# A change to a kernel

A Trainium2 kernel in raw Bass. Each change is traced through the code before it is run; then its result is given, and at the end why.

## The inputs

From the reference program:

~~~python
D_MODEL = 1024
BATCH = 1
SEQ = 512
DEPTH = 1
DEC_BATCH = 8
DEC_SEQ = 8
PAST_LEN = 1024
PAGE_SIZE = 128
POOL_WIDTH = D_MODEL // 2
POOL_WINDOWS = (2, 4, 8, 16)
POOL_GROUPS = len(POOL_WINDOWS)
POOL_GROUP_WIDTH = POOL_WIDTH // POOL_GROUPS
POOL_STATE = max(POOL_WINDOWS) - 1
HEAD_DIM = 64
N_HEADS = (D_MODEL - POOL_WIDTH) // HEAD_DIM
N_KV = 2
REP = N_HEADS // N_KV
NSA_WIDTH = N_HEADS * HEAD_DIM
KV_WIDTH = N_KV * HEAD_DIM
L_CMP = 32
STRIDE = 16
L_SEL = 64
TOP_N = 16
WINDOW = 512
N_BUCKETS = 32
MAX_DIST = 128
D_FF = ((8 * D_MODEL // 3 + 127) // 128) * 128
IN_WIDTH = POOL_WIDTH + NSA_WIDTH + 6 * KV_WIDTH + 3 * N_HEADS
ALPHA = (2.0 * DEPTH) ** 0.25
BETA = (8.0 * DEPTH) ** -0.25
Q_BLOCK = 64
LN_EPS = 1e-5
NEG = -1e30
kernel_name = "hymba_pool_nsa_macaron_decode_step"
~~~

The reference program's inputs, by name, type and shape:

~~~text
x_prompt: float32 [1, 512, 1024]
x_sample: float32 [8, 8, 1024]
c_prompt: float32 [1, 1024]
c_sample: float32 [8, 1024]
cache_k_cmp: float32 [1, 80, 128, 2, 64]
cache_v_cmp: float32 [1, 80, 128, 2, 64]
cache_k_slc: float32 [1, 80, 128, 2, 64]
cache_v_slc: float32 [1, 80, 128, 2, 64]
page_table: int32 [8, 8]
state_k_win: float32 [1, 8, 512, 2, 64]
state_v_win: float32 [1, 8, 512, 2, 64]
state_pool: float32 [1, 8, 15, 512]
w_ada: float32 [1, 1024, 9216]
b_ada: float32 [1, 9216]
ln_gain: float32 [1, 3, 1024]
ln_bias: float32 [1, 3, 1024]
w_ffn1_in: float32 [1, 1024, 5632]
w_ffn1_out: float32 [1, 2816, 1024]
w_ffn2_in: float32 [1, 1024, 5632]
w_ffn2_out: float32 [1, 2816, 1024]
w_in: float32 [1, 1024, 1816]
w_phi_k1: float32 [1, 2048, 64]
w_phi_k2: float32 [1, 64, 64]
w_phi_v1: float32 [1, 2048, 64]
w_phi_v2: float32 [1, 64, 64]
cmp_pos: float32 [1, 32, 64]
w_pool: float32 [1, 4, 128, 128]
pool_scale: float32 [1, 512]
w_out: float32 [1, 1024, 1024]
rel_bias: float32 [8, 32]
~~~

## The kernel

This version passes the check below. Parts that the changes do not touch are left out, as marked.

~~~python
from contextlib import ExitStack
import numpy as np
import concourse.bass as bass
from concourse import mybir
F32 = mybir.dt.float32
F32R = mybir.dt.float32r
I32 = mybir.dt.int32
ALU = mybir.AluOpType
ACT = mybir.ActivationFunctionType
AX = mybir.AxisListType
P = 128
D = 1024
KT = D // P
TP = 512
NB = 8
NI = 8
TS = NB * NI
T = TP + TS
HT = T // 2
NC = 1 + NB
TT, NT = 96, T // 96
FF = 2816
FT = FF // P
NH, NG, REP, DH = 8, 2, 4, 64
PAST, PAGE = 1024, 128
NPG = PAST // PAGE
WIN = 512
LC, STR = 32, 16
CP = (TP - LC) // STR + 1
# ... lines 30 to 43 left out
WCH = KT * P
OUTK = (8, 7, 7)
# ... lines 46 to 48 left out
CH0, SL0 = {}, {}
_c, _s = 0, [0, 0]
for _n, _k, _a, _b in PHASES:
    CH0[_n], SL0[_n] = _c, tuple(_s)
    _c, _s = _c + _k, [_s[0] + _a, _s[1] + _b]
NCHUNK = _c
PV_BADA, PV_G, PV_B, PV_PS = 0, 72, 96, 120
PV_N = 124
SHIFT = (0, 24, 48)
SCALE = (8, 32, 56)
GATE = (16, 40, 64)
ACOL = 256
ADA_PRE, ADA_IN, ADA_OUT = 8, FT, 36 - 8 - FT
# ... lines 62 to 67 left out
def build(nc, x_prompt, x_sample, c_prompt, c_sample, cache_k_cmp, cache_v_cmp, cache_k_slc, cache_v_slc,
# ... lines 69 to 73 left out
    ds = bass.ds
    with ExitStack() as ctx:
        def sb(name, shape, dt=F32, where=ctx):
            return where.enter_context(nc.sbuf_tensor(name, shape, dt))
        def sem(name):
            return ctx.enter_context(nc.semaphore(name))
        XT = sb("XT", [P, KT, T])
        RAW = sb("RAW", [P, 2, WCH])
        WH = sb("WH", [P, 2, WCH], F32R)
        WL = sb("WL", [P, 2, WCH], F32R)
        AW = sb("AW", [P, 2, WCH])
        ADA = sb("ADA", [P, 72, NC])
        PV = sb("PV", [P, PV_N])
        CT = sb("CT", [P, KT, 32])
        SEL = sb("SEL", [P, NC])
        IDN = sb("IDN", [P, P])
        ONE = sb("ONE", [P, P])
        EPSC = sb("EPSC", [P, 1])
        IX = sb("IX", [1, NB * NPG], I32)
        T2 = sb("T2", [P, 2, T])
        RSUM = sb("RSUM", [P, P])
        COV = sb("COV", [P, NBLK])
        JV = sb("JV", [P, NBLK - 3])
        RCN = sb("RCN", [P, PST])
# ... lines 98 to 103 stand in the diff
        HH = sb("HH", [P, FT, T], F32R, over)
        HL = sb("HL", [P, FT, T], F32R, over)
        over.close()
        AR2N, AR1N = 2 * KT * T, 2 * FT * T
        AR2 = sb("AR2", [P, AR2N])
        AR1 = sb("AR1", [P, AR1N])
        def carve(ar, size, sizes):
            at, out = 0, {}
            for name, n in sizes:
                out[name] = ar[:, at:at + n]
                at += n
# ... lines 115 to 123 stand in the diff
        BTD = nc.dram_tensor("bt_dram", [NH, BTW], F32, kind="Internal").ap()
        BWD = nc.dram_tensor("bw_dram", [NH, BWW], F32, kind="Internal").ap()
        raw_full = [sem("raw_full0"), sem("raw_full1")]
# ... lines 127 to 129 left out
        slot_free = [sem("slot_free0"), sem("slot_free1")]
        ada_full = [sem("ada_full0"), sem("ada_full1")]
        apre_full = [sem(f"apre_full{n}") for n in range(ADA_PRE)]
        ada_mm = sem("ada_mm")
        ada_s = sem("ada_s")
        ada_sum = sem("ada_sum")
        hh_done = sem("hh_done")
        hl_done = sem("hl_done")
        consts = sem("consts")
# ... lines 139 to 145 left out
        ct_ready = sem("ct_ready")
        pv_t = sem("pv_t")
        x_t = sem("x_t")
# ... lines 149 to 151 left out
        stat_in, stat_mm = sem("stat_in"), sem("stat_mm")
        PIVOT_SUM, PIVOT, Z_SUM, Z_LAST, MEAN, RSTD = (lambda i, q=q: 6 * i + q + 1 for q in range(6))
        PIVOT_MM, PIVOT_BC, PART_MM, ZLAST_MM, SQLAST_MM, MEAN_BC, RSTD_BC = (lambda i, q=q: 7 * i + q + 1 for q in range(7))
        dev_ready = sem("dev_ready")
# ... lines 156 to 163 stand in the diff
        us_ready = sem("us_ready")
        xn_read = sem("xn_read")
        uh_done = sem("uh_done")
        u_split = sem("u_split")
        y_t = [sem("y_t0"), sem("y_t1")]
        y_a, y_d = sem("y_a"), sem("y_d")
# ... lines 170 to 176 stand in the diff
            dst, src = YN[0:n, t, half * 512:half * 512 + 512], ps[0:n, y_bank(t, half), :]
            if eng is nc.scalar:
                nc.scalar.activation(dst, src, ACT.Copy).then_inc(y_a, 1)
            else:
                nc.vector.tensor_copy(dst, src).then_inc(y_d, 1)
        def psv(s):
            return ps[:, 2 * s:2 * s + 2, 0:HT]
        def tok2(ap):
            return ap.rearrange("p (h t) -> p h t", h=2)
        def tile_at(tensor, m):
            return tensor[:, ds(m, 1), :].rearrange("p a (h t) -> p (a h) t", h=2)
        def load_chunk(sp, n, slot, parts):
            sp.wait_ge(split_done, n + 1)
            for dst, src in parts:
                sp.dma_start(dst, src).then_inc(raw_full[slot], 16)
# ... lines 192 to 194 left out
        for ph, k, _a2, _b2 in PHASES:
# ... lines 196 to 199 left out
        def landed(ph, slot, k):
            return RF0[ph][slot] + 16 * DMAS[ph] * (k + 1)
        def hi(act, n, slot, full):
            act.wait_ge(raw_full[slot], full)
            act.wait_ge(chunk_mm, n + 1)
            nc.scalar.activation(WH[:, slot, :], RAW[:, slot, :], ACT.Copy).then_inc(hi_done, 1)
        def lo(dve, n, slot):
# ... lines 207 to 220 stand in the diff
                                                  R[:, k, h * HT:(h + 1) * HT], start=(k == 0 and q == 0),
# ... lines 222 to 227 stand in the diff
                if hook is not None and k == 6:
                    hook()
                if made is not None:
                    pe.wait_ge(u_split, made + k + 1)
                for q, (W, R) in enumerate(((WH, RH), (WH, RL), (WL, RH))):
# ... lines 233 to 245 left out
        def split_args(ph, j, it=None, per=0):
            n = CH0[ph] + j
            slot = n % 2
            k = (j - (slot - CH0[ph]) % 2) // 2
            full = landed(ph, slot, k)
            if it is not None:
                n = n + it * per
                full = full + it * (16 * DMAS[ph] * (per // 2))
            return n, slot, full
        AFTER = ("ffn1_in", "w_in", "ffn2_in")
        UCNT = (0, 1, 3)
        def mod_dve(m, i):
            buf = T2[:, m % 2, :]
            if m >= 2:
                nc.vector.wait_ge(u_split, KT * UCNT[i] + m - 1)
# ... lines 261 to 264 left out
            sc = ADA[:, SCALE[i] + m, 1:NC].unsqueeze(2).to_broadcast([P, NB, NI])
# ... lines 266 to 268 left out
            nc.vector.tensor_tensor(us, us, sh, ALU.add).then_inc(u32_ready, 1)
        def mod_lo(dve, m, i):
            dve.wait_ge(uh_done, KT * UCNT[i] + m + 1)
            nc.vector.tensor_tensor(UL[:, m, :], T2[:, m % 2, :], UH[:, m, :].bitcast(F32),
                                    ALU.subtract).then_inc(u_split, 1)
        def mod_hi(act, m, i):
            act.wait_ge(u32_ready, KT * i + m + 1)
            nc.scalar.activation(UH[:, m, :], T2[:, m % 2, :], ACT.Copy).then_inc(uh_done, 1)
        SQA = AR2[:, 0:KT * T].rearrange("p (m t) -> p m t", m=KT)
        SQB = AR1[:, AR1N - KT * T:AR1N].rearrange("p (m t) -> p m t", m=KT)
# ... lines 279 to 285 stand in the diff
                                      start=True, stop=True)
# ... lines 287 to 294 stand in the diff
            token_sums(RS, 4, 0).then_inc(stat_mm, 1)
        def pivot_spread(pe, i):
            pe.wait_ge(stat_in, PIVOT(i))
            token_spread(PIV, 6).then_inc(stat_mm, 1)
        def part_sums(pe, i):
            pe.wait_ge(stat_in, Z_SUM(i))
            token_sums(RS, 4, 0)
        def ln_pe(pe, i):
            pe.wait_ge(sq_summed, i + 1)
            token_sums(SQS[i][:, 0, :], 4, NT).then_inc(stat_mm, 1)
            pe.wait_ge(stat_in, Z_LAST(i))
            token_sums(XT[:, KT - 1, :], 5, 0).then_inc(stat_mm, 1)
            pe.wait_ge(slot_free[0], SL0[f"ln{i}"][0] + 1)
            pe.wait_ge(sq_ready, KT * (i + 1))
            token_sums(SQS[i][:, KT - 1, :], 0, 0).then_inc(stat_mm, 1)
            pe.wait_ge(stat_in, MEAN(i))
            token_spread(MUS, 6).then_inc(stat_mm, 1)
            pe.wait_ge(stat_in, RSTD(i))
            token_spread(RSV, 4).then_inc(stat_mm, 1)
        def pivot_dve(dve, i, tiles):
            dve.wait_ge(stat_mm, PIVOT_MM(i))
            nc.vector.tensor_scalar(PIV, ps[0:TT, 4, 0:NT], 1.0 / (tiles * P), None, ALU.mult).then_inc(stat_in, 1)
        def deviations(dve, i, m0, m1):
            dve.wait_ge(stat_mm, PIVOT_BC(i))
            for m in range(m0, m1):
                nc.vector.tensor_tensor(tok2(SQS[i][:, m, :]), tok2(XT[:, m, :]), BMU, ALU.subtract).then_inc(dev_ready, 1)
        def squares(act, i, m0, m1):
            for m in range(m0, m1):
                act.wait_ge(dev_ready, KT * i + m + 1)
                nc.scalar.activation(SQS[i][:, m, :], SQS[i][:, m, :], ACT.Square).then_inc(sq_ready, 1)
# ... lines 325 to 338 left out
        def ln_dve(dve, i, mod):
            dve.wait_ge(stat_mm, PART_MM(i))
            nc.vector.tensor_scalar(STT[:, NT:3 * NT], ps[0:TT, 4, 0:2 * NT], 1.0 / D, None, ALU.mult)
            nc.vector.drain()
            dve.wait_ge(stat_mm, ZLAST_MM(i))
            nc.vector.scalar_tensor_tensor(out=MUS, in0=ps[0:TT, 5, 0:NT], scalar=1.0 / D, in1=ZA,
                                           op0=ALU.mult, op1=ALU.add).then_inc(stat_in, 1)
# ... lines 346 to 350 left out
            nc.vector.tensor_tensor(REST, QA, REST, ALU.subtract)
            nc.vector.drain()
            dve.wait_ge(stat_mm, SQLAST_MM(i))
            nc.vector.scalar_tensor_tensor(out=VAR, in0=ps[0:TT, 0, 0:NT], scalar=1.0 / D, in1=REST,
                                           op0=ALU.mult, op1=ALU.add).then_inc(var_ready, 1)
            nc.vector.drain()
# ... lines 357 to 391 stand in the diff
                    nc.scalar.activation(XT[:, m, :], XT[:, m, :], ACT.Identity,
                                         bias=PV[:, PV_B + 8 * i + m:PV_B + 8 * i + m + 1],
                                         scale=PV[:, PV_G + 8 * i + m:PV_G + 8 * i + m + 1]).then_inc(ln_out, 1)
# ... lines 395 to 398 left out
                if m >= 2:
                    act.wait_ge(u_split, KT * UCNT[mod] + m - 1)
                nc.scalar.activation(T2[:, m % 2, 0:TP], XT[:, m, 0:TP], ACT.Identity, bias=ADA[:, SHIFT[mod] + m, 0:1],
                                     scale=ADA[:, SCALE[mod] + m, 0:1]).then_inc(xn_read, 1)
                act.wait_ge(us_ready, KT * (mod - 1) + m + 1)
                act.wait_ge(xn_read, KT * (mod - 1) + m + 1)
                nc.scalar.activation(UH[:, m, :], T2[:, m % 2, :], ACT.Copy).then_inc(uh_done, 1)
        def ln_pool(pool, i, mod):
            sq = SQS[i]
            for m in range(1, KT - 1):
                pool.wait_ge(sq_ready, KT * i + m + 1)
# ... lines 410 to 417 stand in the diff
                    pool.wait_ge(u_split, KT * UCNT[mod] + m - 1)
                xs = XT[:, m, TP:T].rearrange("p (b t) -> p b t", b=NB)
                us = T2[:, m % 2, TP:T].rearrange("p (b t) -> p b t", b=NB)
                sc = ADA[:, SCALE[mod] + m, 1:NC].unsqueeze(2).to_broadcast([P, NB, NI])
                sh = ADA[:, SHIFT[mod] + m, 1:NC].unsqueeze(2).to_broadcast([P, NB, NI])
# ... lines 423 to 436 stand in the diff
                                            PV[:, PV_B + 8 * i + m:PV_B + 8 * i + m + 1], ALU.mult, ALU.add).then_inc(ln_out, 1)
        def residual(dve, m, s, gate, count):
            dve.wait_ge(chunk_mm, count)
            g = ADA[:, ds(m + GATE[gate], 1), :]
            buf = T2[:, 0, :]
            nc.vector.tensor_tensor(buf[:, 0:HT].unsqueeze(1), ps[:, 2 * s:2 * s + 1, 0:HT],
                                    g[:, :, 0:1].to_broadcast([P, 1, HT]), ALU.mult)
            nc.vector.tensor_tensor(buf[:, HT:TP].unsqueeze(1), ps[:, 2 * s + 1:2 * s + 2, 0:TP - HT],
                                    g[:, :, 0:1].to_broadcast([P, 1, TP - HT]), ALU.mult)
            nc.vector.tensor_tensor(buf[:, TP:T].rearrange("p (b t) -> p b t", b=NB),
                                    ps[:, 2 * s + 1, TP - HT:HT].rearrange("p (b t) -> p b t", b=NB),
                                    g[:, 0, 1:NC].unsqueeze(2).to_broadcast([P, NB, NI]),
                                    ALU.mult).then_inc(slot_free[s], 1)
# ... lines 450 to 453 left out
            nc.vector.tensor_tensor(RS[:, :].unsqueeze(1), RS[:, :].unsqueeze(1), XT[:, ds(m, 1), :], ALU.add)
        def ffn_pe(pe, i):
            a, b = f"ffn{i}_in", f"ffn{i}_out"
            def in_body(it, first):
                for j in range(4):
                    s = j % 2
# ... lines 460 to 471 stand in the diff
                in_body(it, False)
            if i == 1:
                ada_add(pe, ADA_PRE + ADA_IN - 1, 1, 4, 2 * ADA_IN * NC)
            pe.wait_ge(hl_done, FT * i + 1)
            def out_body(it, ada):
                for s in range(2):
                    pe.wait_ge(slot_free[s], SL0[b][s] + 1 + it)
                    k0 = 0
                    n = it * 2 + (s + ADA_PRE + ADA_IN)
                    for c, nk in enumerate(OUTK):
# ... lines 482 to 489 stand in the diff
            with pe.Fori(0, KT // 2 - 1) as it:
                out_body(it, i == 1)
            it = KT // 2 - 1
            for s in range(2):
                pe.wait_ge(slot_free[s], SL0[b][s] + 1 + it)
                k0 = 0
                for c, nk in enumerate(OUTK):
                    j = 3 * s + c
                    product(pe, CH0[b] + it * 6 + j, (CH0[b] + j) % 2, s, k0, nk, HH, HL, c == 0, c == 2)
                    k0 += nk
                    if j == 0:
                        pivot_sums(pe, 2 * i - 2)
                    elif j == 1:
                        pivot_spread(pe, 2 * i - 2)
                    elif j == 4:
# ... lines 505 to 512 stand in the diff
            for j in range(4):
                q = 4 * (FT // 2 - 1) + j
                ph, k = next_chunk(a, q)
                in_act(act, i, a, FT // 2 - 1, j, split_args(ph, k))
            assert ADA_OUT // 2 == KT // 2 - 1
            with act.Fori(0, KT // 2 - 1) as it:
# ... lines 519 to 530 left out
        def in_act(act, i, a, it, j, nxt):
            if nxt:
                hi(act, *nxt)
            if i == 1 and j == 2:
                ada_copy(act, it * 2 + ADA_PRE, 0, 1)
            f = it * 2 + j // 2
            if j % 2 == 0:
                act.wait_ge(chunk_mm, CH0[a] + it * 4 + (j + 3))
                nc.scalar.activation(tok2(MU[:, :]), psv(0), ACT.Silu).then_inc(slot_free[0], 1)
            else:
                act.wait_ge(slot_free[1], SL0[a][1] + 2 + it * 2 + j // 2)
                nc.scalar.activation(HH[:, ds(f, 1), :], T2[:, 0, :].unsqueeze(1), ACT.Copy).then_inc(hh_done, 1)
            if i == 1 and j == 3:
                ada_copy(act, it * 2 + (ADA_PRE + 1), 1, 1)
# ... lines 545 to 556 left out
        def ffn_dve(dve, i):
# ... lines 558 to 586 left out
            for j in range(6):
# ... lines 588 to 594 left out
                elif j == 2:
                    deviations(dve, q, 0, 4)
                    residual(dve, KT - 2, 0, 0 if i == 1 else 2, CH0[b] + it * 6 + (2 + 3))
                    nc.vector.drain()
                    dve.sem_inc(stat_in, 1)
                elif j == 3:
                    deviations(dve, q, 4, KT - 1)
# ... lines 602 to 619 stand in the diff
                    c = j % 3
                    k0, nk = sum(OUTK[:c]), OUTK[c]
# ... lines 622 to 629 stand in the diff
            with sp.Fori(ADA_OUT // 2 if i == 1 else 0, KT // 2) as it:
                out_body(it, False)
        wav = w_ada[0].rearrange("(k p) n -> p k n", p=P)
        def ada_load(sp, n, half):
            sp.wait_ge(ada_mm, n * 2 + (half + 1))
            sp.dma_start(AW[:, half, :].rearrange("p (k n) -> p k n", k=4),
                         wav[:, 4 * half:4 * half + 4, ds(n * ACOL, ACOL)]).then_inc(ada_full[half], 16)
        def ada_part(pe, n, odd, half, pre=None):
            if half == 0:
                pe.wait_ge(ada_s, n + 1)
            if pre is None:
                pe.wait_ge(ada_full[half], (n - ADA_PRE) * 16 + 16)
                src = AW[:, half, :]
            else:
                pe.wait_ge(apre_full[n], 16)
                src = pre[:, half * 4 * ACOL:(half + 1) * 4 * ACOL]
            for k in range(4):
                mm = nc.tensor.matmul(ps[32 * k:32 * k + 32, 6 + odd, 0:ACOL], CT[:, 4 * half + k, :],
# ... lines 648 to 663 stand in the diff
                                    PV[:, dst:dst + n].unsqueeze(2).to_broadcast([P, n, NC]), ALU.add)
            nc.vector.drain()
        def ada_fold(i):
            g = PV[:, PV_G + 8 * (i - 1):PV_G + 8 * i].unsqueeze(2).to_broadcast([P, KT, NC])
            b = PV[:, PV_B + 8 * (i - 1):PV_B + 8 * i].unsqueeze(2).to_broadcast([P, KT, NC])
            sc, sh = (ADA[:, q[i]:q[i] + KT, :] for q in (SCALE, SHIFT))
# ... lines 670 to 675 left out
        def ada_evac_in(dve):
            dve.wait_ge(ada_sum, 2 + ADA_PRE + 1 + ADA_IN)
# ... lines 678 to 694 left out
        QT = v1["QT"].rearrange("p (m t) -> p m t", m=15)
        NAT = v1["NAT"].rearrange("p (t n) -> p t n", t=5)
        NATP = v1["PX"][:, 0:1024].rearrange("p (t n) -> p t n", t=2)
        MKC, MVC, MKS, MVS, MKW, MVW, MG = 8, 9, 10, 11, 12, 13, 14
# ... lines 699 to 702 left out
        def win_parts(slot, c0, c1):
            wv = w_in[0].rearrange("(k p) n -> p k n", p=P)
            dst = RAW[:, slot, :].rearrange("p (k n) -> p k n", k=KT)
            return [(dst[:, :, 0:64], wv[:, :, c0]), (dst[:, :, 64:128], wv[:, :, c1])]
        NATG = []
# ... lines 708 to 710 left out
        for k, t in enumerate((3, 4)):
            NATG.append((t, (0, 1, 2, 3), NATP[:, k, :]))
        def attn_sp(sp):
            a = "w_in"
# ... lines 715 to 723 stand in the diff
                sp.dma_start(WPHI[:, kv], w1[0].rearrange("(l p) h -> p l h", p=P)).then_inc(phi_full, 16)
            sp.wait_ge(ix_in, 16)
            with sp.Fori(0, 2) as it:
# ... lines 727 to 739 left out
            slot = n0 % 2
            dst = RAW[:, slot, :].rearrange("p (k n) -> p k n", k=KT)
# ... lines 742 to 745 left out
            def out_load(q, j):
                slot = (n0 + j) % 2
                cols = ds((q + j) * P, P)
                dst = RAW[:, slot, :].rearrange("p (k n) -> p k n", k=KT)
# ... lines 750 to 895 left out
        def nat_pe(pe, k0, k1):
            for k in range(k0, k1):
                t, tiles, dst = NATG[k]
# ... lines 899 to 904 left out
        def nat_act(act, k0, k1):
            for k in range(k0, k1, 2):
                t, tiles, dst = NATG[k]
# ... lines 908 to 910 left out
        def nat_dve(dve, k0, k1):
            for k in range(k0 + 1, k1, 2):
                t, tiles, dst = NATG[k]
# ... lines 914 to 1124 left out
        def attn_act(act):
            a = "w_in"
            def evac(m, s, scale, n):
                act.wait_ge(chunk_mm, n + 3)
                dst = QT[:, ds(m, 1), :].rearrange("p a (h t) -> p (a h) t", h=2)
# ... lines 1130 to 1134 left out
            for m0, its, scale in ((4, 2, QSC), (8, 3, 1.0)):
                with act.Fori(0, its) as it:
                    for j in range(2):
                        n, slot, full = split_args(a, m0 + j + 1, it, 2)
# ... lines 1139 to 1177 left out
            with act.Fori(0, REP) as it:
                for i in range(16):
# ... lines 1180 to 1184 left out
                    if i % 2 == 1:
                        k = i - 1
                        nk = (item(k)[1] + 1) * P
# ... lines 1188 to 1198 left out
            def keys(it):
                act.wait_ge(ss_mm, it + 1)
                for k in range(6):
                    act.wait_ge(sk_t, it * 6 + (k + 7))
                    dst = KTS[:, k // 2, 512 * (k % 2):512 * (k % 2) + 512] if k < 4 else KTW[:, k - 4, 0:512]
                    nc.scalar.activation(dst, ps[:, 4 + k % 2, :], ACT.Copy).then_inc(sk_a, 1)
            def pair_act(it, load, last):
# ... lines 1206 to 1222 left out
                nc.scalar.activation(SPT[:, 1024:1536], ps[:, 4, :], ACT.Copy).then_inc(sp_a, 1)
# ... lines 1224 to 1238 left out
            act.wait_ge(o_d, 2)
            act.wait_ge(pm_done, 4)
            act.wait_ge(kv_out, 16 * KV_STORES)
# ... lines 1242 to 1250 stand in the diff
                n, slot, _f = split_args(*next_chunk(a, j))
                lo(dve, n, slot)
            dve.wait_ge(win_done, 15)
# ... lines 1254 to 1301 left out
            with dve.Fori(0, REP) as it:
# ... lines 1303 to 1311 left out
                def evac(i):
                    nk = (item(i)[1] + 1) * P
# ... lines 1314 to 1345 left out
            with dve.Fori(0, 4) as it:
# ... lines 1347 to 1401 left out
                nc.vector.tensor_tensor(OW[:, 0:DH], OW[:, 0:DH], SO[:, 2], ALU.add).then_inc(ow_ready, 1)
                nc.vector.drain()
            for m in range(KT):
                dve.wait_ge(uh_done, KT * 2 + m + 1)
                nc.vector.tensor_tensor(UL[:, m, :], QT[:, m, :], UH[:, m, :].bitcast(F32), ALU.subtract).then_inc(u_split, 1)
            nc.vector.memset(RS[:, :], 0.0)
            nc.vector.drain()
# ... lines 1409 to 1419 stand in the diff
                    residual_last(dve, 1, 1, CH0["w_out"] + j + 3)
                    continue
                residual(dve, j, j % 2, 1, CH0["w_out"] + j + 3)
# ... lines 1423 to 1426 left out
        LP = LC // 2
# ... lines 1428 to 1432 left out
        PM = AR1[:, oPM:oPM + 4 * LP * 32].rearrange("p (v g l n) -> p v g l n", v=2, g=NG, l=LP)
# ... lines 1434 to 1436 left out
        KSN = v3["KSN"].rearrange("p (b j n) -> p b j n", b=2, j=NPG)
        KWN = v3["KWN"].rearrange("p (b j n) -> p b j n", b=2, j=4)
        VWN = v3["VWN"].rearrange("p (b j n) -> p b j n", b=2, j=4)
        KTS = v3["KTS"].rearrange("p (b t) -> p b t", b=2)
        KTW = v3["KTW"].rearrange("p (b t) -> p b t", b=2)
# ... lines 1442 to 1470 left out
        BV = MU[:, 144:146]
# ... lines 1472 to 1571 left out
        def prompt_blocks(eng, kv):
            for g in range(NG):
                for q in range(2):
                    src = QT[64 * g:64 * g + 64, MKC + kv, :]
                    src = bass.AP(src.tensor, src.offset + q, [list(src.ap[0]), [2, LP], [STR, CP]])
                    dst = PM[64 * q:64 * q + 64, kv, g, :, 0:CP]
# ... lines 1578 to 1586 left out
        def compress_evac(eng, kv, q):
            for b in range(NB):
# ... lines 1589 to 1591 left out
                for g in range(NG):
                    dst = KT8[64 * q:64 * q + 64, g, b]
                    src = ps[64 * g:64 * g + 64, 2 * (b % 2) + q, :].rearrange("p (j l) -> p l j", l=8)
# ... lines 1595 to 1606 left out
        def compress_gelu(act, kv):
# ... lines 1608 to 1614 left out
            nc.scalar.activation(HG[:, NB * CS:NB * CS + CP], ps[:, 6 + kv, 0:CP], ACT.Gelu_apprx_tanh,
                                 bias=BV[:, kv:kv + 1]).then_inc(hg_ready, 1)
        block = ctx.enter_context(nc.Block())
        @block.sync
        def _(sp):
            sp.dma_start(CN[0:1, :], c_prompt).then_inc(c_in, 16)
            sp.dma_start(CN[1:NC, :], c_sample).then_inc(c_in, 16)
            for at, src in ((PV_BADA, b_ada[0].rearrange("(t p) -> t p", p=P)),
# ... lines 1623 to 1625 left out
                sp.dma_start(PVN[at:at + src.shape[0], :], src).then_inc(vec_in, 16)
            for t in range(4):
                sp.dma_start(XN[:, t, :], x_prompt[0, t * P:(t + 1) * P, :]).then_inc(x_in, 16)
# ... lines 1629 to 1637 stand in the diff
            for t, half, done, count in ((0, 0, y_a, 1), (1, 0, y_a, 2), (2, 0, y_d, 1), (3, 0, y_d, 2), (4, 0, y_d, 3),
                                         (0, 1, y_a, 3), (1, 1, y_d, 4), (2, 1, y_a, 4), (3, 1, y_d, 5), (4, 1, y_a, 5)):
                sp.wait_ge(done, count)
                dst = y_p[0, t * P:(t + 1) * P, :] if t < 4 else y_s.rearrange("b t n -> (b t) n")
                sp.dma_start(dst[:, half * 512:half * 512 + 512],
                             YN[0:P if t < 4 else TS, t, half * 512:half * 512 + 512]).then_inc(y_out, 16)
# ... lines 1644 to 1646 left out
        def _(pool):
# ... lines 1648 to 1653 left out
            nc.gpsimd.affine_select(out=IDN[:, :], in_=IDN[:, :], compare_op=ALU.not_equal, fill=1.0, base=0,
                                    pattern=[[-1, P]], channel_multiplier=1).then_inc(consts, 1)
# ... lines 1656 to 1700 left out
        def _(act):
            act.sem_inc(kt_a, 2)
            act.sem_inc(ada_s, 2)
# ... lines 1704 to 1706 left out
            nc.scalar.activation(CSL[0:NC, :], CN[0:NC, :], ACT.Silu).then_inc(c_silu, 1)
            act.wait_ge(c_t, 1)
# ... lines 1709 to 1725 stand in the diff
            ln_act(act, 0, 1)
            attn_act(act)
# ... lines 1728 to 1733 left out
        def _(pe):
            pe.sem_inc(chunk_mm, 2)
            pe.sem_inc(ada_mm, 2)
            pe.sem_inc(ada_sum, 2)
# ... lines 1738 to 1743 left out
            pe.wait_ge(consts, 1)
            pe.wait_ge(c_silu, 1)
            for k in range(KT):
                mm = nc.tensor.transpose(ps[:, 6, k * NC:(k + 1) * NC], CSL[0:NC, k * P:(k + 1) * P], IDN[0:NC, 0:NC])
# ... lines 1748 to 1769 stand in the diff
            ln_pe(pe, 1)
            ffn_pe(pe, 2)
            ln_pe(pe, 2)
            for s in range(2):
                pe.wait_ge(slot_free[s], SL0["y"][s] + 1)
            def y_tile(t, m):
                n = P if t < 4 else TS
                return nc.tensor.transpose(ps[0:n, y_bank(t, m // 4), (m % 4) * P:(m % 4 + 1) * P],
# ... lines 1778 to 1786 stand in the diff
            pe.wait_ge(y_d, 1)
            for k in range(4):
                mm = y_tile(4, k)
# ... lines 1790 to 1795 left out
        def _(dve):
# ... lines 1797 to 1804 left out
            dve.sem_inc(slot_free[0], 1)
            dve.sem_inc(slot_free[1], 1)
# ... lines 1807 to 1825 stand in the diff
            ln_dve(dve, 1, 2)
            ffn_dve(dve, 2)
            ln_dve(dve, 2, None)
            for t, half in ((2, 0), (3, 0), (4, 0), (1, 1), (3, 1)):
                y_evac(dve, t, half)
# ... lines 1831 to 1854 left out
~~~

## The check

Each version is built for the chip and then run in the instruction-level simulator with its race detector on. The run must end, and the outputs must be finite and agree with the reference within bounds. A version can fail by a data race, a semaphore race, a deadlock, NaN or inf, wrong values, a read of memory that it has not written, or a refusal by the build. The simulator fills memory that was never written with NaN and refuses most reads of bytes that still belong to an earlier tile. The race detector takes semaphore waits and drains, with what follows from them, as order. Queue order serves between TensorE's matmuls and transposes, except in the row-tile case below; on another engine it does not order a compute instruction's write after an earlier compute instruction's read, whatever the distance. It also counts as data races, when nothing orders them, two engines on one PSUM bank and 32-partition quadrant, reads included; two matmuls from different row tiles of one tiling mode into one bank and quadrant; and two Pool instructions in which different Q7 cores both read or both write the same 16 partitions, the cores being counted from each operand's start partition. A wait on an engine's compute instruction covers its earlier compute instructions. Most reads of SBUF or PSUM bytes last written under another tensor's name are refused, padding included.

## Change 1, to the kernel above

~~~diff
--- before.py
+++ after.py
@@ -98,6 +98,7 @@
         MU = sb("MU", [P, T])
         RS = sb("RS", [P, T])
         STT = sb("STT", [TT, 9 * NT])
+        ADS = RS[:, 0:2 * ACOL]
         over = ExitStack()
         UH = sb("UH", [P, KT, T], F32R, over)
         UL = sb("UL", [P, KT, T], F32R, over)
@@ -115,9 +116,10 @@
             assert at <= size, (at, size)
             return out
         v0 = carve(AR1, AR1N, [("XN", 5 * D), ("CN", D), ("CSL", D), ("PVN", P), ("TAB", NBKT), ("BT", BTW), ("BW", BWW),
-                               ("AP", ADA_PRE * 1024)])
-        AP1, AP2 = (v.rearrange("p (s n) -> p s n", n=KT * ACOL) for v in (v0["AP"], AR2[:, 0:ADA_PRE * 1024]))
-        APRE = [(AP1, AP2)[n % 2][:, n // 2, :] for n in range(ADA_PRE)]
+                               ("AP", (ADA_PRE - 1) * KT * ACOL)])
+        AP = v0["AP"].rearrange("p (s n) -> p s n", n=KT * ACOL)
+        APRE = [AP[:, n, :] for n in range(ADA_PRE - 1)] + [AW[:, :, :].rearrange("p s n -> p (s n)")]
+        PRE = [c for q in range(ADA_PRE // 2) for c in (q, q + ADA_PRE // 2)]
         XN = v0["XN"].rearrange("p (t n) -> p t n", t=5)
         CN, CSL, PVN, TAB, BT, BW = (v0[k] for k in ("CN", "CSL", "PVN", "TAB", "BT", "BW"))
         ps = ctx.enter_context(nc.psum_tensor("ps", [P, 8, 512], F32))
@@ -156,8 +158,6 @@
         sq_ready = sem("sq_ready")
         sq_summed = sem("sq_summed")
         var_ready, sd_ready = sem("var_ready"), sem("sd_ready")
-        mu_copied = sem("mu_copied")
-        centered = sem("centered")
         normed = sem("normed")
         ln_out = sem("ln_out")
         u32_ready = sem("u32_ready")
@@ -170,7 +170,7 @@
         y_out = sem("y_out")
         YN = AR1[:, 0:5 * D].rearrange("p (t n) -> p t n", t=5)
         def y_bank(t, half):
-            return ((0, 1, 2, 3, 2), (6, 7, 0, 1, 3))[half][t]
+            return ((0, 1, 2, 3, 2), (0, 1, 6, 7, 3))[half][t]
         def y_evac(eng, t, half):
             n = P if t < 4 else TS
             eng.wait_ge(y_t[half], t + 1)
@@ -207,14 +207,16 @@
             dve.wait_ge(hi_done, n + 1)
             nc.vector.tensor_tensor(WL[:, slot, :], RAW[:, slot, :], WH[:, slot, :].bitcast(F32),
                                     ALU.subtract).then_inc(split_done, 1)
-        def first_pair(pe, ph, made):
+        def first_begin(pe, ph):
             pe.wait_ge(split_done, CH0[ph] + 1 + 3)
             for s in range(2):
                 pe.wait_ge(slot_free[s], SL0[ph][s] + 1)
-            for k in range(KT):
-                pe.wait_ge(u_split, made + k + 1)
-                for s in range(2):
-                    w = (CH0[ph] + s) % 2
+        def first_step(pe, ph, made, k0, nk):
+            for s in range(2):
+                w = (CH0[ph] + s) % 2
+                for k in range(k0, k0 + nk):
+                    if s == 0:
+                        pe.wait_ge(u_split, made + k + 1)
                     for q, (W, R) in enumerate(((WH, UH), (WH, UL), (WL, UH))):
                         for h in range(2):
                             mm = nc.tensor.matmul(ps[:, 2 * s + h, 0:HT], W[:, w, k * P:(k + 1) * P],
@@ -222,6 +224,11 @@
                                                   stop=(k == KT - 1 and q == 2))
                     if k == KT - 1:
                         mm.then_inc(chunk_mm, 1)
+        def first_pair(pe, ph, made):
+            first_begin(pe, ph)
+            for k in range(KT - 2):
+                first_step(pe, ph, made, k, 1)
+            first_step(pe, ph, made, KT - 2, 2)
         def product(pe, n, wslot, uslot, k0, nk, RH, RL, first, last, made=None, hook=None):
             pe.wait_ge(split_done, n + 3)
             for k in range(nk):
@@ -279,7 +286,6 @@
         SQS = (SQA, SQB, SQA)
         PIV, ZA, QA, MUS, DEV, REST, VAR, SDV, RSV = (STT[:, q * NT:(q + 1) * NT] for q in range(9))
         BMU, BRS = ps[:, 6:8, 0:HT], ps[:, 4:6, 0:HT]
-        OWN = 4
         def token_sums(src, bank, col):
             for j in range(NT):
                 mm = nc.tensor.matmul(ps[0:TT, bank, col + j:col + j + 1], src[:, j * TT:(j + 1) * TT], ONE[:, 0:1],
@@ -287,8 +293,8 @@
             return mm
         def token_spread(stat, bank):
             for j in range(NT):
-                mm = nc.tensor.matmul(ps[:, bank + j // 3, (j % 3) * TT:(j % 3 + 1) * TT],
-                                      stat[:, j:j + 1].to_broadcast([TT, P]), IDN[0:TT, 0:TT], start=True, stop=True)
+                mm = nc.tensor.transpose(ps[:, bank + j // 3, (j % 3) * TT:(j % 3 + 1) * TT],
+                                         stat[:, j:j + 1].to_broadcast([TT, P]), IDN[0:TT, 0:TT])
             return mm
         def pivot_sums(pe, i):
             pe.wait_ge(stat_in, PIVOT_SUM(i))
@@ -357,35 +363,30 @@
             dve.sem_inc(slot_free[0], 1)
             dve.wait_ge(sd_ready, i + 1)
             nc.vector.reciprocal(RSV, SDV).then_inc(stat_in, 1)
+            def center(m):
+                nc.vector.tensor_tensor(tok2(XT[:, m, :]), tok2(XT[:, m, :]), BMU, ALU.subtract)
+            dve.wait_ge(stat_mm, MEAN_BC(i))
+            center(0)
+            center(1)
             if mod is not None:
                 lo(dve, *split_args(AFTER[mod], 1)[:2])
-            def center(m):
-                if m < OWN:
-                    nc.vector.tensor_tensor(XT[:, m, :], XT[:, m, :], MU[:, :], ALU.subtract)
-            dve.wait_ge(mu_copied, i + 1)
-            center(0)
-            center(1)
             dve.wait_ge(stat_mm, RSTD_BC(i))
             nc.vector.drain()
             for m in range(KT + 1):
                 if m < KT:
-                    if 2 <= m < OWN:
+                    if m >= 2:
                         nc.vector.drain()
-                    if m >= OWN:
-                        dve.wait_ge(centered, (KT - OWN) * i + m - OWN + 1)
                     nc.vector.tensor_tensor(tok2(XT[:, m, :]), tok2(XT[:, m, :]), BRS, ALU.mult).then_inc(normed, 1)
-                    if m + 2 < OWN:
+                    if m + 2 < KT:
                         center(m + 2)
                 if mod is not None and m >= 1:
                     mod_lo(dve, m - 1, mod)
         def ln_act(act, i, mod):
             squares(act, i, KT - 1, KT)
+            act.wait_ge(var_ready, i + 1)
+            nc.scalar.activation(SDV, VAR, ACT.Sqrt, bias=EPSC[0:TT, :]).then_inc(sd_ready, 1)
             if mod is not None:
                 hi(act, *split_args(AFTER[mod], 1))
-            act.wait_ge(var_ready, i + 1)
-            nc.scalar.activation(SDV, VAR, ACT.Sqrt, bias=EPSC[0:TT, :]).then_inc(sd_ready, 1)
-            act.wait_ge(stat_mm, MEAN_BC(i))
-            nc.scalar.activation(tok2(MU[:, :]), BMU, ACT.Copy).then_inc(mu_copied, 1)
             for m in range(KT):
                 act.wait_ge(normed, KT * i + m + 1)
                 if mod is None:
@@ -410,8 +411,6 @@
                 pool.drain()
                 a = nc.gpsimd.tensor_tensor(sq[:, 0, :], sq[:, 0, :], sq[:, m, :], ALU.add)
             a.then_inc(sq_summed, 1)
-            def center(m):
-                nc.gpsimd.tensor_tensor(XT[:, m, :], XT[:, m, :], MU[:, :], ALU.subtract).then_inc(centered, 1)
             def modulated(m):
                 pool.wait_ge(normed, KT * i + m + 1)
                 if m >= 2:
@@ -423,14 +422,9 @@
                 nc.gpsimd.tensor_tensor(us, xs, sc, ALU.mult)
                 pool.drain()
                 nc.gpsimd.tensor_tensor(us, us, sh, ALU.add).then_inc(us_ready, 1)
-            pool.wait_ge(mu_copied, i + 1)
-            center(OWN)
-            for m in range(KT):
-                if mod is not None:
+            if mod is not None:
+                for m in range(KT):
                     modulated(m)
-                if 1 <= m < KT - OWN:
-                    center(OWN + m)
-            if mod is not None:
                 for m in range(KT):
                     pool.wait_ge(xn_read, KT * (mod - 1) + m + 1)
                     nc.gpsimd.tensor_scalar(XT[:, m, :], XT[:, m, :], PV[:, PV_G + 8 * i + m:PV_G + 8 * i + m + 1],
@@ -460,12 +454,13 @@
                     if not first or j > 1:
                         pe.wait_ge(slot_free[s], SL0[a][s] + 1 + it * 2 + j // 2)
                         product(pe, CH0[a] + it * 4 + j, (CH0[a] + j) % 2, s, 0, KT, UH, UL, True, True)
-                    elif j == 0:
-                        first_pair(pe, a, KT * (0 if i == 1 else 3))
+                    elif j == 0 and i == 2:
+                        first_pair(pe, a, KT * 3)
                     if i == 1:
                         n = it * 2 + (j // 2 + ADA_PRE)
-                        ada_part(pe, n, j // 2, j % 2)
                         if j % 2 == 1:
+                            ada_part(pe, n, j // 2, 0)
+                            ada_part(pe, n, j // 2, 1)
                             ada_add(pe, n - 1, 1 - j // 2, 4, it * (4 * NC) + (j // 2) * 2 * NC)
             in_body(0, True)
             with pe.Fori(1, FT // 2) as it:
@@ -482,8 +477,9 @@
                         j = 3 * s + c
                         product(pe, CH0[b] + it * 6 + j, (CH0[b] + j) % 2, s, k0, nk, HH, HL, c == 0, c == 2)
                         k0 += nk
-                        if ada and c < 2:
-                            ada_part(pe, n, s, c)
+                        if ada and c == 1:
+                            ada_part(pe, n, s, 0)
+                            ada_part(pe, n, s, 1)
                     if ada:
                         ada_add(pe, n, s, 5, it * (4 * NC) + s * 2 * NC)
             assert ADA_OUT // 2 == KT // 2 - 1
@@ -505,8 +501,9 @@
                         part_sums(pe, 2 * i - 2)
         def ffn_act(act, i):
             a, b = f"ffn{i}_in", f"ffn{i}_out"
+            hi(act, *split_args(a, 2))
             for j in range(4):
-                in_act(act, i, a, 0, j, split_args(a, j + 1) if j else None)
+                in_act(act, i, a, 0, j, split_args(a, j + 1) if j > 1 else None)
             with act.Fori(1, FT // 2 - 1) as it:
                 for j in range(4):
                     in_act(act, i, a, it, j, split_args(a, j + 1, it, 4))
@@ -602,18 +599,29 @@
                     nc.vector.tensor_scalar(XT[:, KT - 1, :], XT[:, KT - 1, :], ALPHA, None, ALU.mult)
                     nc.vector.drain()
             residual_last(dve, q, 0 if i == 1 else 2, CH0[b] + it * 6 + (5 + 3))
+        def ffn_in_load(sp, i, it, j, w1):
+            a = f"ffn{i}_in"
+            slot = (CH0[a] + j) % 2
+            col = (it * 2 + j // 2) * P + (j % 2) * FF
+            load_chunk(sp, CH0[a] + it * 4 + j, slot,
+                       [(RAW[:, slot, :].rearrange("p (k n) -> p k n", k=KT),
+                         w1[0].rearrange("(k p) n -> p k n", p=P)[:, :, ds(col, P)])])
         def ffn_sp(sp, i, w1, w2):
             a, b = f"ffn{i}_in", f"ffn{i}_out"
-            w1v = w1[0].rearrange("(k p) n -> p k n", p=P)
             w2v = w2[0].rearrange("(k p) n -> p k n", p=P)
-            with sp.Fori(0, FT // 2) as it:
+            if i == 1:
                 for j in range(4):
-                    slot = (CH0[a] + j) % 2
-                    col = (it * 2 + j // 2) * P + (j % 2) * FF
-                    load_chunk(sp, CH0[a] + it * 4 + j, slot,
-                               [(RAW[:, slot, :].rearrange("p (k n) -> p k n", k=KT), w1v[:, :, ds(col, P)])])
-                    if i == 1:
-                        ada_load(sp, it * 2 + (j // 2 + ADA_PRE), j % 2)
+                    if j >= 2:
+                        ffn_in_load(sp, 1, 0, j, w1)
+                    if j % 2 == 1:
+                        ada_load(sp, j // 2 + ADA_PRE, 0)
+                        ada_load(sp, j // 2 + ADA_PRE, 1)
+            with sp.Fori(1 if i == 1 else 0, FT // 2) as it:
+                for j in range(4):
+                    ffn_in_load(sp, i, it, j, w1)
+                    if i == 1 and j % 2 == 1:
+                        ada_load(sp, it * 2 + (j // 2 + ADA_PRE), 0)
+                        ada_load(sp, it * 2 + (j // 2 + ADA_PRE), 1)
             def out_body(it, ada):
                 for j in range(6):
                     slot = (CH0[b] + j) % 2
@@ -622,8 +630,9 @@
                     load_chunk(sp, CH0[b] + it * 6 + j, slot,
                                [(RAW[:, slot, 0:nk * P].rearrange("p (k n) -> p k n", k=nk),
                                  w2v[:, k0:k0 + nk, ds((it * 2 + j // 3) * P, P)])])
-                    if ada and j % 3 < 2:
-                        ada_load(sp, it * 2 + (j // 3 + ADA_PRE + ADA_IN), j % 3)
+                    if ada and j % 3 == 1:
+                        ada_load(sp, it * 2 + (j // 3 + ADA_PRE + ADA_IN), 0)
+                        ada_load(sp, it * 2 + (j // 3 + ADA_PRE + ADA_IN), 1)
             if i == 1:
                 with sp.Fori(0, ADA_OUT // 2) as it:
                     out_body(it, True)
@@ -648,16 +657,16 @@
                                       src[:, k * ACOL:(k + 1) * ACOL], start=(half == 0), stop=(half == 1),
                                       tile_position=(0, 32 * k))
             mm.then_inc(ada_mm, 1)
-        def ada_add(pe, n, odd, bank, col):
+        def ada_add(pe, n, odd, bank, col, src=T2[:, 1, 0:2 * ACOL]):
             pe.wait_ge(ada_s, n + 3)
             for c in range(2):
-                mm = nc.tensor.matmul(ps[:, bank, ds(col + c * NC, NC)], T2[:, 1, odd * ACOL + c * P:odd * ACOL + (c + 1) * P],
+                mm = nc.tensor.matmul(ps[:, bank, ds(col + c * NC, NC)], src[:, odd * ACOL + c * P:odd * ACOL + (c + 1) * P],
                                       SEL[:, :], start=True, stop=True)
             mm.then_inc(ada_sum, 1)
-        def ada_copy(act, n, odd, late):
+        def ada_copy(act, n, odd, late, dst=T2[:, 1, 0:2 * ACOL]):
             act.wait_ge(ada_mm, n * 2 + 4)
             act.wait_ge(ada_sum, n + 1 + late)
-            nc.scalar.activation(T2[:, 1, odd * ACOL:(odd + 1) * ACOL], ps[:, 6 + odd, 0:ACOL], ACT.Copy).then_inc(ada_s, 1)
+            nc.scalar.activation(dst[:, odd * ACOL:(odd + 1) * ACOL], ps[:, 6 + odd, 0:ACOL], ACT.Copy).then_inc(ada_s, 1)
         def ada_evac(dst, bank, c0, n):
             nc.vector.tensor_tensor(ADA[:, dst:dst + n, :],
                                     ps[:, bank, c0:c0 + n * NC].rearrange("p (t c) -> p t c", c=NC),
@@ -715,9 +724,9 @@
             n0 = CH0[a]
             def columns(it, at, j, c0, c1, b):
                 load_chunk(sp, it * 2 + (n0 + at + j), (n0 + j) % 2, win_parts((n0 + j) % 2, ds(c0, 64), ds(c1, 64)))
-                if b is not None:
+                if b is not None and j == 1:
                     sp.wait_ge(chunk_mm, 2 + CH0["w_in"])
-                    for p in range(4 * j, 4 * j + 4):
+                    for p in range(NPG):
                         page_load(sp, 1, b, p, vpg_sp)
             sp.wait_ge(ada_mm, 2 + 72)
             for kv, w1 in enumerate((w_phi_k1, w_phi_v1)):
@@ -1242,9 +1251,11 @@
             for m in range(KT):
                 nc.scalar.activation(UH[:, m, :], QT[:, m, :], ACT.Copy).then_inc(uh_done, 1)
             for j in range(8):
+                if j == KT - 1:
+                    squares(act, 1, KT - 2, KT - 1)
                 hi(act, *split_args(*next_chunk("w_out", j)))
-                if j >= 5:
-                    squares(act, 1, 3 * j - 15, min(3 * j - 12, KT - 1))
+                if 5 <= j < KT - 1:
+                    squares(act, 1, 3 * j - 15, 3 * j - 12)
         def attn_dve(dve):
             a = "w_in"
             for j in range(1, 15):
@@ -1409,11 +1420,13 @@
             dve.wait_ge(ln_out, KT)
             for j in range(8):
                 n, slot, _f = split_args(*next_chunk("w_out", j))
+                if j == KT - 1:
+                    deviations(dve, 1, KT - 2, KT - 1)
                 lo(dve, n, slot)
                 if j == 4:
                     pivot_dve(dve, 1, 4)
-                elif j >= 5:
-                    deviations(dve, 1, 3 * j - 15, min(3 * j - 12, KT - 1))
+                elif 5 <= j < KT - 1:
+                    deviations(dve, 1, 3 * j - 15, 3 * j - 12)
                 if j == KT - 1:
                     nc.vector.tensor_scalar(XT[:, j, :], XT[:, j, :], ALPHA, None, ALU.mult)
                     nc.vector.drain()
@@ -1629,9 +1642,12 @@
             sp.dma_start(XN[0:TS, 4, :], x_sample.rearrange("b t n -> (b t) n")).then_inc(x_in, 16)
             sp.dma_start(TAB[0:NH, :], rel_bias).then_inc(tab_in, 16)
             sp.dma_start(IX[:, :], page_table.rearrange("(a b) n -> a (b n)", a=1)).then_inc(ix_in, 16)
-            for n in range(ADA_PRE):
+            for n, c in enumerate(PRE):
                 sp.dma_start(APRE[n].rearrange("p (k n) -> p k n", k=KT),
-                             wav[:, :, n * ACOL:(n + 1) * ACOL]).then_inc(apre_full[n], 16)
+                             wav[:, :, c * ACOL:(c + 1) * ACOL]).then_inc(apre_full[n], 16)
+                if n == 1:
+                    for j in range(2):
+                        ffn_in_load(sp, 1, 0, j, w_ffn1_in)
             ffn_sp(sp, 1, w_ffn1_in, w_ffn1_out)
             attn_sp(sp)
             ffn_sp(sp, 2, w_ffn2_in, w_ffn2_out)
@@ -1709,17 +1725,28 @@
             act.wait_ge(consts, 1)
             nc.scalar.activation(CT[:, :, 0:NC], ps[:, 6, 0:KT * NC].rearrange("p (k c) -> p k c", c=NC),
                                  ACT.Copy).then_inc(ct_ready, 1)
-            for f in range(KT):
-                s = f % 2
+            def x_evac(f):
                 act.wait_ge(x_t, f + 1)
-                nc.scalar.activation(XT[:, f, 0:TP], ps[:, 2 * s, :], ACT.Copy)
-                nc.scalar.activation(XT[:, f, TP:T], ps[:, 2 * s + 1, 0:TS], ACT.Copy).then_inc(slot_free[s], 1)
-            with act.Fori(0, ADA_PRE // 2) as it:
+                nc.scalar.activation(XT[:, f, 0:TP], ps[:, 0, :], ACT.Copy)
+                nc.scalar.activation(XT[:, f, TP:T], ps[:, 1, 0:TS], ACT.Copy).then_inc(slot_free[0], 1)
+            def ada_copies(q):
                 for n in range(2):
-                    ada_copy(act, it * 2 + n, n, 0)
+                    ada_copy(act, 2 * q + n, n, 0, ADS)
+            x_evac(0)
+            x_evac(2)
+            ada_copies(0)
+            x_evac(4)
+            x_evac(6)
             for j in range(2):
                 hi(act, *split_args("ffn1_in", j))
-            for m in range(KT):
+            mod_hi(act, 0, 0)
+            mod_hi(act, 1, 0)
+            ada_copies(1)
+            mod_hi(act, 2, 0)
+            mod_hi(act, 3, 0)
+            ada_copies(2)
+            ada_copies(3)
+            for m in range(4, KT):
                 mod_hi(act, m, 0)
             act.wait_ge(bt_out, 32)
             ffn_act(act, 1)
@@ -1748,22 +1775,36 @@
             mm.then_inc(c_t, 1)
             pe.wait_ge(vec_in, 64)
             nc.tensor.transpose(ps[:, 4, 0:PV_N], PVN[0:PV_N, :], IDN[0:PV_N, 0:PV_N]).then_inc(pv_t, 1)
+            def ada_parts(q):
+                for n in (2 * q, 2 * q + 1):
+                    for j in range(2):
+                        ada_part(pe, n, n % 2, j, APRE[n])
+            def ada_adds(q):
+                for n in (2 * q, 2 * q + 1):
+                    ada_add(pe, n, n % 2, 5 - q % 2, n * 2 * NC, ADS)
             pe.wait_ge(x_in, 80)
             for f in range(KT):
                 s = f % 2
+                if f == 4:
+                    pe.wait_ge(ct_ready, 1)
+                    pe.wait_ge(consts, 2)
+                    ada_parts(0)
+                elif f == 5:
+                    ada_adds(0)
                 pe.wait_ge(slot_free[s], f // 2 + 1)
                 for t in range(4):
                     nc.tensor.transpose(ps[:, 2 * s, t * P:(t + 1) * P], XN[:, t, f * P:(f + 1) * P], IDN[:, :])
                 nc.tensor.transpose(ps[:, 2 * s + 1, 0:TS], XN[0:TS, 4, f * P:(f + 1) * P],
                                     IDN[0:TS, 0:TS]).then_inc(x_t, 1)
-            pe.wait_ge(ct_ready, 1)
-            pe.wait_ge(consts, 2)
-            for n in range(ADA_PRE):
-                for j in range(2):
-                    ada_part(pe, n, n % 2, j, APRE[n])
-                if n:
-                    ada_add(pe, n - 1, (n - 1) % 2, 5, (n - 1) * 2 * NC)
-            ada_add(pe, ADA_PRE - 1, 1, 5, (ADA_PRE - 1) * 2 * NC)
+            first_begin(pe, "ffn1_in")
+            first_step(pe, "ffn1_in", 0, 0, 2)
+            for q in range(1, ADA_PRE // 2):
+                ada_parts(q)
+                if q == 3:
+                    pe.wait_ge(u_split, 3)
+                ada_adds(q)
+            for q in range(1, ADA_PRE // 2):
+                first_step(pe, "ffn1_in", 0, 2 * q, 2)
             ffn_pe(pe, 1)
             ln_pe(pe, 0)
             attn_pe(pe)
@@ -1778,9 +1819,12 @@
                                            XT[:, m, t * P:t * P + n], IDN[:, :])
             for m in range(KT):
                 pe.wait_ge(ln_out, 2 * KT + m + 1)
-                for t in range(4):
-                    if m == 4 and t >= 2:
-                        pe.wait_ge(y_a, t - 1)
+                for t in range(2 if m in (4, 5) else 4):
+                    if m == 4:
+                        pe.wait_ge(y_a, t + 1)
+                    if m == 6 and t >= 2:
+                        y_tile(t, 4)
+                        y_tile(t, 5)
                     mm = y_tile(t, m)
                     if m % 4 == 3:
                         mm.then_inc(y_t[m // 4], 1)
@@ -1807,19 +1851,30 @@
             dve.wait_ge(pv_t, 1)
             nc.vector.tensor_copy(PV[:, :], ps[:, 4, 0:PV_N])
             nc.vector.drain()
-            dve.wait_ge(ada_sum, 2 + ADA_PRE)
-            ada_evac(0, 5, 0, 2 * ADA_PRE)
-            nc.vector.tensor_scalar(ADA[:, 8:16, :], ADA[:, 8:16, :], 1.0, None, ALU.add)
-            nc.vector.drain()
-            dve.wait_ge(slot_free[0], 5)
-            dve.wait_ge(slot_free[1], 5)
-            for j in range(2):
-                lo(dve, *split_args("ffn1_in", j)[:2])
-            for m in range(KT + 1):
-                if m < KT:
+            def x_evac(f):
+                dve.wait_ge(x_t, f + 1)
+                nc.vector.tensor_copy(XT[:, f, 0:TP], ps[:, 2, :])
+                nc.vector.tensor_copy(XT[:, f, TP:T], ps[:, 3, 0:TS]).then_inc(slot_free[1], 1)
+            x_evac(1)
+            x_evac(3)
+            for q in range(ADA_PRE // 2):
+                dve.wait_ge(ada_sum, 2 + 2 * q + 2)
+                c = 4 * q * NC
+                ada_evac(SHIFT[0] + 2 * q, 5 - q % 2, c, 2)
+                ada_evac(SCALE[0] + 2 * q, 5 - q % 2, c + 2 * NC, 2)
+                sc = ADA[:, SCALE[0] + 2 * q:SCALE[0] + 2 * q + 2, :]
+                nc.vector.tensor_scalar(sc, sc, 1.0, None, ALU.add)
+                nc.vector.drain()
+                dve.wait_ge(slot_free[0], 2 if q == 0 else 5)
+                for m in (2 * q, 2 * q + 1):
                     mod_dve(m, 0)
-                if m >= 1:
-                    mod_lo(dve, m - 1, 0)
+                if q == 0:
+                    x_evac(5)
+                    x_evac(7)
+                    for j in range(2):
+                        lo(dve, *split_args("ffn1_in", j)[:2])
+                for m in (2 * q, 2 * q + 1):
+                    mod_lo(dve, m, 0)
             ffn_dve(dve, 1)
             ln_dve(dve, 0, 1)
             attn_dve(dve)
~~~

### Trace

1. Hunks in order.
- ADS names `RS[:, 0:512]`.
- Seven pre-tiles (7·2048 columns) move to AR1, and the eighth takes AW. PRE is 0,4,1,5,2,6,3,7.
- `mu_copied` and `centered` go.
- `y_bank` half 1 becomes 0,1,6,7,3.
- `first_pair` splits into `first_begin` and `first_step`.
- `token_spread` uses `transpose`.
- All centering moves to DVE, reading BMU (banks 6, 7).
- Both halves of an ada part sit at odd j, or at c==1.
- `hi` of chunk 2 moves earlier, SP loads are regrouped, and page loads sit at j==1.
- Tile 6's deviations and squares come before `lo`/`hi`.
- The preamble interleaves x evacuation, ada parts, modulation and first products. The y transposes are reordered.

2. Space. XN, CN, CSL, PVN and TAB take 5120+1024+1024+128+NBKT. With NBKT 32 that is 7328, and 14336 more gives 21664 of AR1N = 2·22·576 = 25344. BTW and BWW are on left-out lines, so the total cannot be formed; 3680 columns remain for them. AW has 2·1024 = 2048 columns, exactly KT·ACOL.

3. Can `ada_load(8, half)` overwrite the eighth pre-tile in AW? It waits `ada_mm` 17 for half 0. The count starts at 2, and parts 0 to 6 give 16, so 17 is part(7,0), the reader of `AW[:,0]`. Half 1 waits 18, part(7,1). This holds exactly. AP no longer lies in AR2, so early UH writes do not touch it. HH writes over AR1 come after chunk 1's last products, which follow every pre-part on PE.

4. x loop. Can PE, ACT and DVE block each other? DVE gives `slot_free` one each. f=0..3 need 1,1,2,2. ACT evacuates 0 and 2, DVE 1 and 3. At f=4 PE issues parts 0,1 (`ada_s` 1 and 2 met by the initial 2), after `ct_ready`, which ends ACT's bank 6 read. f=4 needs `slot_free[0]` 3, given by x_evac(2). ACT copies 0,1 at `ada_mm` 4 and 6. At f=5 the adds need `ada_s` 3 and 4. DVE then passes `ada_sum` 4, runs mod 0,1 and evacuates 5. f=6 needs x_evac(4), and f=7 needs x_evac(5). No cycle. XT[0] is covered by `slot_free[0]` 2, and XT[1] by DVE drains. The ACT increments cannot meet the initial waits early, since each needs a later `x_t`.

5. Later pairs. `first_begin` needs `split_done` 4. ACT's `hi` 0,1 precede `mod_hi`, and DVE's `lo` 0,1 precede `mod_lo`. `first_step` 0,1 waits `u_split` 1,2, and ACT runs mod_hi 0,1 before `ada_copies(1)`. PE parts 2,3 need `ada_s` 3,4; copies 2,3 raise it to 6; adds 2,3 bring `ada_sum` to 6. DVE q=1 waits 6, then mod 2,3. ACT mod_hi 2,3 follow, then copies 4,5 and 6,7. Parts 6,7 need `ada_s` 7,8, given by copies 4,5. Adds 6,7 need `u_split` 3, already reachable, then `ada_s` 9,10. DVE q=3 waits 10. The chain ends.

6. Banks 4 and 5. Adds q=0,2 use bank 5, and q=1,3 bank 4. Adds(1) in bank 4 against DVE's PV read: PE has passed `u_split` 2, after that copy. Adds(2) in bank 5 against evac 0: the same wait. Adds(3) in bank 4 against evac 1: `pe.wait_ge(u_split, 3)` is mod_lo(2), issued after evac 1 and its drain. The duplicate add of n=7 into bank 4 column 0 follows `u_split` 8, after evac 3. Open groups in banks 0 to 3 share no bank with parts or adds, so the Trainium skill's PSUM page on `first_mm` clearing a bank's bits finds nothing to spoil.

7. Mapping. n=2q carries SHIFT tiles 2q,2q+1 at column 4q·NC, and n=2q+1 carries columns of c=q+4, tiles 8+2q, at +2·NC. `ada_evac` reads both so. ADS: copy n waits `ada_sum` n+1, add n−2. A later zeroing of RS by DVE follows `ada_sum` 10. The duplicate add reads T2 slot 1, finite modulated data ordered by `u_split`. copy(9) waits 11, after it.

8. T2: mod_dve(2) waits `u_split` 1 and mod_dve(3) waits 2, both issued earlier by mod_lo. That chain includes ACT's read through `uh_done`.

9. ffn loads. SP's first trip: ada 8 waits 17,18; chunks 2,3; ada 9 waits 19,20, part 8, which PE does at j=1 without needing chunk 2. Middle trip it=5: n=18 waits 37,38, part 17, which ends the previous trip. The out loop has the same shape. ACT's copy waits for both halves, whose last stays at the old place. `hi` of chunk 2 waits `chunk_mm` 3, chunk 0; DVE's lo of chunks 0,1 has freed RAW.

10. Normalisation. center(0),(1) follow MEAN_BC, and a drain precedes the multiplies. center(7) follows multiply 5, and the m=6 drain precedes multiply 6. PE's spread of RSV writes banks 4, 5, not 6, 7. Does a later phase write 6 or 7 while DVE centers? ffn2's `first_pair` waits for all `u_split`. attn_pe's opening is left out, so its lines cannot be tested; a first_pair there would give the same wait. Removed MU copies leave fewer accesses to MU.

11. y. m=4 uses banks 0, 1 after `y_a` 1, 2. ACT's first two evacuations come after its own `ln_out` increments for m=0 to 4, which need only DVE. Banks 6, 7 are first written at m=6 after `ln_out` 7, hence after multiply 6 and center(7). Tiles 4 and 5 of t=2,3 are filled then, so all four column blocks exist before `y_t`.

12. `token_spread`: in [96,128], out [128,96], identity 96, fp32 to fp32, the same value per column. The broadcast operand was already an operand of the matmul.

13. w_out: at j=7 XT[6] is final, since residual 6 ended by reading it into RS. ACT squares 6, then hi; DVE deviations 6, then lo. The two orders agree. First_step's last call has s=0 do k=6,7, then s=1; `chunk_mm` still rises per slot. Page loads keep order and count.

14. Weighing. The riskiest new access is BMU read by DVE through center(7), closed in ffn2 by `u_split` and in y by `ln_out`; next is bank 4's reuse, closed by `u_split` 3. Residual doubt is AR1's unseen widths and attn_pe's opening. No printed line leads to a failure, so a pass is forecast.

Verdict before the run: it passes the check (chance of passing: 82 in 100).

### Result

The version passed the check. It also gave the right result on a Trainium2 chip.

## Why change 1 passed

A near version failed with a data race:

~~~text
PsumBankConflict: PSUM bank conflict (core 0): PE WRITE(ps) and the earlier DVE READ(ps) both use PSUM bank 6, partitions 0-31, and nothing orders them: the earlier instruction is DVE instruction #922 and engine PE is only synchronized with DVE instructions through #919.
Prior Instruction I-9792 : DVE TensorTensor out=[dt.float32@XT_set+4032:[[4608, 128], [1, 576]]] in=[dt.float32@XT_set+4032:[[4608, 128], [1, 576]], dt.float32@ps_set+3072:[[4096, 128], [512, 2], [1, 288]]] op=AluOpType.subtract 
[cut]
~~~

From that version to this one:

~~~diff
--- before.py
+++ after.py
@@ -171,5 +171,5 @@
         YN = AR1[:, 0:5 * D].rearrange("p (t n) -> p t n", t=5)
         def y_bank(t, half):
-            return ((0, 1, 2, 3, 2), (6, 7, 0, 1, 3))[half][t]
+            return ((0, 1, 2, 3, 2), (0, 1, 6, 7, 3))[half][t]
         def y_evac(eng, t, half):
             n = P if t < 4 else TS
@@ -1820,7 +1820,10 @@
             for m in range(KT):
                 pe.wait_ge(ln_out, 2 * KT + m + 1)
-                for t in range(4):
-                    if m == 4 and t >= 2:
-                        pe.wait_ge(y_a, t - 1)
+                for t in range(2 if m in (4, 5) else 4):
+                    if m == 4:
+                        pe.wait_ge(y_a, t + 1)
+                    if m == 6 and t >= 2:
+                        y_tile(t, 4)
+                        y_tile(t, 5)
                     mm = y_tile(t, m)
                     if m % 4 == 3:
~~~

The riskiest spot is the output transposes, whose banks 6 and 7 also hold BMU. In the last normalisation DVE issues `center(m + 2)` after multiply m, so the last BMU read, `center(7)`, follows multiply 5.

Half 1 now uses `(0, 1, 6, 7, 3)`. At m=4 and 5, `range(2 if m in (4, 5) else 4)` admits only t=0 and 1, which write banks 0 and 1 after `y_a` 1 and 2. Banks 6 and 7 are first written at m=6, after `ln_out` 2·8+7 = 23. That count needs `normed` of multiply 6, issued after `center(7)`; a wait on an engine's compute instruction covers its earlier compute instructions. The held-back `y_tile(t, 4)` and `y_tile(t, 5)` run there.

The near version had `(6, 7, 0, 1, 3)` and all four t at m=4, with no `y_a` wait for t=0. PE wrote bank 6 after `ln_out` 21, which covers multiply 4 only. The message fits: `XT_set+4032` is 7·576, tile 7, and `ps_set+3072` is 6·512, bank 6, so the DVE read is `center(7)`, #922, beyond #919. The rule of one engine per bank and 32-partition quadrant, reads included, comes from the check; the Trainium skill's PSUM page supports it for the chip.

The trace in hindsight. The forecast was right. Step 11 decided it, with step 10 placing `center(7)` between multiplies 5 and 6. Its "`ln_out` 7" is counted within the last normalisation; the full value is 23. Step 2 could not form the AR1 total, because BTW and BWW are on left-out lines; the accepted build settles that doubt. Step 10 left attn_pe's opening open; the pass shows no conflict reported there in the simulator, though the lines stay unprinted. Step 13's account of residual 6 reading tile 6 into RS also leans partly on left-out lines.

To carry over. When an engine takes over reads of a PSUM bank inside a pipelined loop, find its last read of that bank and check that the wait before the next writer's first write covers that read or a compute instruction issued after it, not merely the tile being consumed.
